# A change to a kernel

A Trainium2 kernel in raw Bass. Each change is traced through the code before it is run; then its result is given, and at the end why.

## The inputs

From the reference program:

~~~python
D_MODEL = 1024
BATCH = 1
SEQ = 256
DEPTH = 2
N_MIXERS = 2
N_SELF_HEADS = 12
N_MEM_HEADS = 4
HEAD_DIM = 64
SELF_WIDTH = N_SELF_HEADS * HEAD_DIM
MEM_WIDTH = N_MEM_HEADS * HEAD_DIM
MIX_WIDTH = SELF_WIDTH + MEM_WIDTH
N_MEM = 256
D_FF = -(-8 * D_MODEL // (3 * 256)) * 256
FOX_Q_BLOCK = 128
MOBA_BLOCK = 256
MOBA_TOPK = 3
MOBA_Q_CHUNK = 32
N_FOX_LAYERS = (DEPTH + 1) // 2
N_MOBA_LAYERS = DEPTH // 2
FOX_PROJ = 3 * SELF_WIDTH + N_SELF_HEADS + MEM_WIDTH
MOBA_PROJ = 3 * SELF_WIDTH + MEM_WIDTH
NEG = -1e30
RMS_EPS = 1e-6
DEPTH_2 = 1
CHUNK = 64
Q_BLOCK = 128
EPS = 1e-6
MLA_HEADS = 8
QK_NOPE = 64
QK_ROPE = 32
QK_HEAD = QK_NOPE + QK_ROPE
V_HEAD = 64
Q_LORA = 256
KV_LORA = 128
ROPE_THETA = 10000.0
LRU_WIDTH = 1024
LRU_BLOCKS = 8
LRU_BW = LRU_WIDTH // LRU_BLOCKS
CONV_WIDTH = 4
LRU_C = 8.0
PEER_HEADS = 8
N_KEYS = 128
N_EXPERTS = N_KEYS * N_KEYS
PEER_DKEY = 256
PEER_HALF = PEER_DKEY // 2
PEER_TOPK = 16
TOKEN_BLOCK = 128
_drawn_inputs = setup_inputs
def setup_inputs(seed=0):
    out = dict(first_inputs(seed))
    for name, value in second_inputs(seed + 1).items():
        if name != "x":
            out[name + "_2"] = value
    return out
def setup_inputs(seed=0):
    import zlib
    import numpy as np
    out = dict(_drawn_inputs(seed))
    spreads = {}
    factors = {'norm_mix': 3.374,
     'norm_mem': 8.0,
     'b_ada_2': 2.693,
     'norm1_g_2': 8.0,
     'q_a_norm_g_2': 8.0,
     'kv_a_norm_g_2': 8.0,
     'q_norm_g_2': 8.0,
     'k_norm_g_2': 8.0,
     'conv_b_2': 5.206,
     'b_rg_2': 30.474,
     'b_ig_2': 21.498,
     'norm2_g_2': 44.634}
    for name, (base, spread) in spreads.items():
        noise = np.random.default_rng([zlib.crc32(name.encode()), seed]).standard_normal(out[name].shape)
        drawn = base * np.exp(spread * noise) if base else spread * noise
        out[name] = __import__('jax').numpy.asarray(drawn.astype(out[name].dtype))
    for name, factor in factors.items():
        out[name] = (out[name] * factor).astype(out[name].dtype)
    return out
~~~

## The kernel

This version passes the check below. Parts that the changes do not touch are left out, as marked.

~~~python
from contextlib import ExitStack
import numpy as np
import concourse.bass as bass
from concourse import mybir
P = 128
T = 256
NB = T // P
D = 1024
KC = D // P
FF = 2816
NF = FF // P
HEADS = 12
ITEMS = 32
DH = 64
QKH = 96
NOPE, ROPE = 64, 32
MH = 8
LAG = 3
RING = 6
ADA_SLOTS = 3
ADA_FF0 = ADA_SLOTS * (NF - 4) // 2
SPLITS = 3
DMAU = 2
EXPK = 16
GROUPS = 16
# ... lines 26 to 32 stand in the diff
LRU_C = 8.0
F32 = mybir.dt.float32
F32R = mybir.dt.float32r
U32 = mybir.dt.uint32
I32 = mybir.dt.int32
ALU = mybir.AluOpType
ACT = mybir.ActivationFunctionType
AXX = mybir.AxisListType.X
LAYER_TILES = [21, 20]
PAIRS = 4
FUSED = (("qm", 0, 0), ("qm", 1, 1), ("q", 0, 1), ("k", 0, 1), ("v", 0, 1), ("v", 1, 0),
         ("q", 1, 1), ("k", 1, 1), ("q", 2, 1), ("k", 2, 1), ("v", 2, 0), ("v", 3, 0),
         ("q", 3, 1), ("k", 3, 1), ("q", 4, 1), ("k", 4, 1), ("v", 4, 0), ("v", 5, 0),
         ("q", 5, 1), ("k", 5, 1), ("wo", 0, 1), ("wo", 1, 1)) + tuple(("wo", c, 0) for c in range(2, KC))
FREE_STEPS = (5, 10, 11, 17)
PAIR_ORDER = (6, 7, 0, 1, 2, 3, 4, 5)
HELD = 3
EARLY = 6
FQ_BANK = 1
NORM_BANK = 3
ROPE_BANK = 6
WARM = 6
STARTING = 13
PROJ_UNITS = [33, 32]
LAYER_AT = [0, PROJ_UNITS[0] + 3 * NF]
FUSED_AT = [LAYER_AT[0] + 5, LAYER_AT[1] + 4]
def stream_order():
    order = []
    for layer in range(2):
        at, gate = LAYER_AT[layer], 1 - layer
        first = {"q": at + 4 + gate, "k": at + 10 + gate, "v": at + 16 + gate, "qm": at + 22 + gate, "wo": at + 24 + gate}
        order += list(range(at, at + 4 + gate))
        order += [first[kind] + c for kind, c, _ in FUSED]
        order += list(range(at + PROJ_UNITS[layer], at + PROJ_UNITS[layer] + 3 * NF))
    order += list(range(LAT_AT, WA_AT))
    order += [WA_AT + 3 * pair for pair in range(4)]
    order += [WA_AT + 3 * pair + 1 + o for pair in range(4) for o in range(2)]
    order += list(range(WO2_AT, N_UNITS))
    return order
def tile_banks(layer):
    names = [("km", 0), ("km", 1), ("vm", 1)] + [("gate", 0)] * (1 - layer)
    names += [(kind, c) for kind, c, _ in FUSED if kind != "v" or c % 2]
    return {name: a % 4 for a, name in enumerate(names)}
# ... lines 76 to 124 left out
CONST = {}
_at = 0
for _name, _n in (("ident", P), ("ones", T), ("causal", T), ("chunked", T), ("dist", T),
                  ("pick", HEADS * P), ("iota", 16), ("freq", 16)):
    CONST[_name] = _at
    _at += _n
N_CONST = _at
def two_blocks(nc, wstream, x_t, mem_t, cols, const, head_gains, c_rows, positions, w_krope, w_uq, w_ukv,
               w_rg, w_ig, sub_keys, w_ada, expert_u, expert_v, out):
    with ExitStack() as ctx:
# ... lines 135 to 141 left out
        ring = sb("ring", [P, RING * D])
# ... lines 143 to 158 left out
        attn = sb("attn", [P, 4 * KC * T])
        QT = attn[:, 0:2048].rearrange("p (c t) -> p c t", c=KC)
        KT = attn[:, 4096:6144].rearrange("p (c t) -> p c t", c=KC)
        V = attn[:, 6144:8192].rearrange("p (b e) -> p b e", b=NB)
        HT = attn[:, 2048:4096].rearrange("p (c t) -> p c t", c=KC)
# ... lines 164 to 167 left out
        late = sb("late", [P, 8192])
        LG = late[:, 4096:6144].rearrange("p (c t) -> p c t", c=KC)
        MN = late[:, 6144:8192].rearrange("p (c t) -> p c t", c=KC)
# ... lines 171 to 178 left out
        ada_parts = [ada[:, 0:D], ada[:, D:2 * D], late[:, 5120:6144]]
# ... lines 180 to 194 left out
        con = sb("con", [P, N_CONST])
        col = sb("col", [P, N_COLS])
        gains = sb("gains", [P, 2, QKH])
        cs = late[:, 4096:5120]
        pos_i = sb("pos_i", [P, NB], I32)
        wkr = sb("wkr", [P, KC, ROPE])
        wuq = latw[:, 0:2 * MH * QKH].rearrange("p (k e) -> p k e", k=2)
        wukv = latw[:, 2 * MH * QKH:]
        HL, = beneath("heads_lo", [P, 1, KC, T])
        wrg = sb("wrg", [P, KC, P])
        wig = sb("wig", [P, KC, P])
        key_split, = beneath("key_split", [P, 1, 2 * D])
        subk = sb("subk", [P, 16, NKEYS])
        RS = sb("RS", [P, T])
        RM = sb("RM", [P, T])
        mod = sb("mod", [P, 48])
        adat = sb("adat", [P, ADA_SLOTS])
        spare = sb("spare", [P, 1])
        blank = sb("blank", [P, P])
        gs1 = sb("gs1", [P, 8])
        gs2 = sb("gs2", [P, 8])
        nmax = sb("nmax", [P, 8])
        ssum = sb("ssum", [P, 8])
        rsum = sb("rsum", [P, 8])
        FY, FG, FT, FQ = (mid[:, a * T:(a + 1) * T] for a in range(16, 20))
        MG = [latw[:, c * T:(c + 1) * T] for c in range(10)]
        MG += [w[:, 2 * c:2 * c + 2, :].rearrange("p c t -> p (c t)") for w in (wrg, wig) for c in range(4)][:6]
        Y = attn[:, 4096:6144].rearrange("p (c t) -> p c t", c=KC)
        DG = soft[:, 0:2 * T]
        two_sums = sb("two_sums", [P, KC, 2])
        roots = sb("roots", [P, 6, NB])
        gsf = sb("gsf", [P, 8])
        lat_shift = sb("lat_shift", [P, 6])
        query_shift = sb("query_shift", [P, 6])
        KR = sb("KR", [P, NB, 2, ROPE])
        ang = sb("ang", [P, 8, 32])
        hs8 = sb("hs8", [P, 4, 16])
        spl = sb("spl", [P, 5, 8])
        QQ = [(ada if j < 8 else latw)[:, (j % 8) * T:(j % 8 + 1) * T] for j in range(16)]
        S = mid[:, 0:4096]
        side = [attn[:, 2048 + a * D:2048 + (a + 1) * D] for a in range(2)]
        side += [late[:, 4096 + a * D:4096 + (a + 1) * D] for a in range(4)]
        side += [mid[:, 2048 + a * D:2048 + (a + 1) * D] for a in range(2)]
        side += [MEM[:, 4 * a:4 * a + 4, :].rearrange("p c t -> p (c t)") for a in range(2)]
# ... lines 239 to 248 stand in the diff
        EQ = soft[:, KC * 2 * (P + 1):KC * 2 * (P + 1) + 2 * T]
        PROD = tk[:, 1536:2048]
        pk_i = sb("pk_i", [P, 112], U32)
        idx = sb("idx", [P, 3, EXPK], U32)
        dot = sb("dot", [P, 2, EXPK])
        gel = sb("gel", [P, 8])
        wts = sb("wts", [P, 8])
        gexp = sb("gexp", [P, 2, 20])
        prob = sb("prob", [P, 2, EXPK])
        best2 = sb("best2", [P, 2, EXPK])
        ident = con[:, CONST["ident"]:CONST["ident"] + P]
        ones = con[:, CONST["ones"]:CONST["ones"] + T]
        causal = con[:, CONST["causal"]:CONST["causal"] + T]
        chunked = con[:, CONST["chunked"]:CONST["chunked"] + T]
        dist = con[:, CONST["dist"]:CONST["dist"] + T]
        iota16 = con[:, CONST["iota"]:CONST["iota"] + 16]
        freq = con[:, CONST["freq"]:CONST["freq"] + 16]
        def colv(name, c=0):
            return col[:, COLS[name] + c:COLS[name] + c + 1]
        PS = ctx.enter_context(nc.psum_tensor("PS", [P, 8, 512], F32))
        H2N = [PS[:, 4 + 2 * b:6 + 2 * b, :].rearrange("p a e -> p (a e)") for b in range(NB)]
        unit_landed = [sem(f"unit_landed{s}") for s in range(RING)]
        units_begun = sem("units_begun")
        hi_ready = sem("hi_ready")
        split_begun = sem("split_begun")
        mh_ready, ml_ready = sem("mh_ready"), sem("ml_ready")
        xh_ready, xl_ready = sem("xh_ready"), sem("xl_ready")
        fh_ready, fl_ready = sem("fh_ready"), sem("fl_ready")
        latent_loaded = sem("latent_loaded")
        blank_set, units_set = sem("blank_set"), sem("units_set")
        mem_landed = sem("mem_landed")
        cols_loaded, x_loaded, setup_loaded = sem("cols_loaded"), sem("x_loaded"), sem("setup_loaded")
        const_loaded = sem("const_loaded")
        ada_landed = [sem(f"ada_landed{s}") for s in range(ADA_SLOTS)]
        ada_used = sem("ada_used")
        x_updated = sem("x_updated")
        tile_for = {"act": sem("tile_for_act"), "vec": sem("tile_for_vec"), "res": sem("tile_for_residual"),
                    "std": sem("sum_for_std")}
        took = {"act": sem("act_took"), "vec": sem("vec_took"), "res": x_updated, "std": sem("std_ready")}
        residual_squared, summed = sem("residual_squared"), sem("summed")
        squared, normed, mem_normed = sem("squared"), sem("normed"), sem("mem_normed")
        vec_step, act_step = sem("vec_step"), sem("act_step")
# ... lines 291 to 322 left out
        row_landed = [sem(f"row_landed{k}") for k in range(SLOTS)]
        h2_ready = sem("h2_ready")
        diag_ready, row_used = sem("diag_ready"), sem("row_used")
# ... lines 326 to 346 left out
        def raw(u):
            return ring[:, (u % RING) * D:(u % RING + 1) * D]
# ... lines 349 to 377 left out
        def _(sp):
# ... lines 379 to 384 left out
            def load(u, a, i=None):
                sp.dma_start(ring[:, (u % RING) * D:(u % RING + 1) * D], unit_rows(a, i)).then_inc(unit_landed[u % RING], 16)
            for layer in range(2):
                at = LAYER_AT[layer]
                for u in range(at, at + PROJ_UNITS[layer]):
# ... lines 390 to 393 left out
                    if u == RING:
                        sp.dma_start(con[:], const).then_inc(const_loaded, 16)
                    if u >= RING:
                        sp.wait_ge(units_begun, u - RING + 1)
                    load(u, order[u])
                at += PROJ_UNITS[layer]
                with sp.Fori(0, 3 * NF // RING) as i:
                    for m in range(RING):
                        sp.wait_ge(units_begun, i * RING + (at + m - RING + 1))
                        load(at + m, at + m, i)
            def load_side(pair):
                for j in range(2 * pair, 2 * pair + 2):
                    sp.dma_start(side[j], unit_rows(order[SPLIT_UNITS + j])).then_inc(query_landed[pair], 16)
            for u in range(LAT_AT, SPLIT_UNITS + 16 - SIDE):
                if u == WL_AT + RING:
                    sp.wait_ge(rec_ready, KC)
                    load_side(3)
                    load_side(4)
                    load_side(1)
                if u == WO2_AT + RING:
                    sp.wait_ge(split_begun, WL_AT + 1)
                    load_side(0)
                if u == SPLIT_UNITS + RING - 1:
                    sp.wait_ge(split_begun, WO2_AT + 1)
                    load_side(2)
                sp.wait_ge(units_begun, u - RING + 1)
                load(u, order[u + SIDE] if u >= SPLIT_UNITS else order[u])
            sp.wait_ge(result_ready, 1)
            sp.dma_start(out[0], XNAT[:, 0, :]).then_inc(stored, 16)
            for g in range(2):
                sp.wait_ge(result_ready, g + 2)
                sp.dma_start(out[1][:, g * 512:(g + 1) * 512], XNAT[:, 1, g * 512:(g + 1) * 512]).then_inc(stored, 16)
            sp.wait_ge(stored, 16 * 3)
        @block.gpsimd
        def _(gp):
            gp.wait_ge(unit_landed[RING - 1], 16)
            for dst, src in ((cs, c_rows), (gains[:], head_gains), (pos_i[:], positions), (wkr[:], w_krope)):
                gp.dma_start(dst, src).then_inc(setup_loaded, 16)
            for s in range(ADA_SLOTS):
                gp.dma_start(ada_parts[s], w_ada[s]).then_inc(ada_landed[s], 16)
            with gp.Fori(1, 48 // ADA_SLOTS) as i:
                for s in range(ADA_SLOTS):
                    gp.wait_ge(ada_used, i * ADA_SLOTS + (s + 1 - ADA_SLOTS))
                    gp.dma_start(ada_parts[s],
                                 w_ada[bass.ds(i * ADA_SLOTS + s, 1)].rearrange("o p e -> (o p) e")).then_inc(ada_landed[s], 16)
            gp.wait_ge(down_done, 2 * NF)
            for dst, src in ((wuq, w_uq), (wukv, w_ukv), (wrg[:], w_rg), (wig[:], w_ig)):
# ... lines 441 to 447 stand in the diff
                    gp.wait_ge(tables_joined, 16 * JOINS)
                    gp.wait_ge(idx_ready, 1)
                elif i == EXPK // 2 or k == 0:
                    gp.wait_ge(idx_ready, n + 2)
                if i in freed_by_query:
                    gp.wait_ge(query_made, freed_by_query[i])
                if i >= SLOTS:
                    gp.wait_ge(row_used, i - SLOTS + 1)
                gp.indirect_dma_start(UV[i % SLOTS], None, expert_uv,
                                      bass.IndirectOffsetOnAxis(ap=idx[:, n % 3, k:k + 1], axis=0)
                                      ).then_inc(row_landed[i % SLOTS], 16)
            for i in range(ROWS):
                row(i)
        @block.tensor
        def _(pe):
            due, one, own = counts()
            free = {}
            made = {"act": 0, "vec": 0, "res": 0, "std": 0}
            unit = [0]
            def begin(bank):
                if bank in free:
                    pe.wait_ge(*free[bank])
            def handed(bank, by):
                made[by] += 1
                free[bank] = (took[by], made[by])
                return 1
            def slot_of(u):
                pe.wait_ge(unit_landed[u % RING], 16 * (u // RING + 1))
                return lambda k: ring[:, (u % RING) * D + k * P:(u % RING) * D + (k + 1) * P]
            def next_unit():
                unit[0] += 1
                return slot_of(unit[0] - 1)
            def tile_T(bank, by, src, waits=None):
                begin(bank)
                w = next_unit()
                for k in range(KC):
                    if waits is not None:
                        pe.wait_ge(waits, due(waits))
                    mm = pe.matmul(PS[:, bank, 0:T], w(k), src[:, k, :], start=(k == 0), stop=(k == KC - 1))
                    if k == 0:
                        mm.then_inc(units_begun, 1)
                mm.then_inc(tile_for[by], handed(bank, by))
            def split_T(out, u, i, xh, xl, hi_waits=None, lo_waits=None):
# ... lines 491 to 509 left out
            def pair_half(bank, u, half, x):
# ... lines 511 to 515 left out
                for b in range(NB):
                    for q in range(4):
                        k = 4 * half + q
                        whi, wlo = (w[:, q * T:(q + 1) * T] for w in (hi_of(u), lo_of(u)))
                        for x, w in ((xh, whi), (xh, wlo), (xl, whi)):
                            first = b == 0 and q == 0 and w is whi and x is xh
                            mm = pe.matmul(PS[:, bank, b * T:(b + 1) * T], x[:, k, b * P:(b + 1) * P], w,
                                           start=first and half == 0, stop=(k == KC - 1 and x is xl), skip_group_check=True)
                            if first:
# ... lines 525 to 539 left out
            def keep_busy(times, bank=6):
                for _ in range(times):
                    pe.matmul(PS[:, bank, 0:T], ident, ones, start=True, stop=True)
            def transpose_tile(bank, by, parts):
                begin(bank)
                for q, (src, m, n) in enumerate(parts):
                    mm = pe.transpose(PS[0:n, bank, q * P:q * P + m], src, ident[0:m, 0:m])
                mm.then_inc(tile_for[by], handed(bank, by))
            def group_scores(layer, g):
# ... lines 549 to 567 left out
                for hh, r in enumerate(rows):
                    if fox:
                        c0 = CONST["pick"] + (2 * pair + hh) * P
                        mm = pe.matmul(PS[:, 4 + hh, 0:nk], con[r, c0:c0 + P], FT[r, 0:nk], start=False, stop=True)
                        mm.then_inc(scores_ready, 1)
            def group_turn(layer, g):
# ... lines 574 to 579 left out
                for hh in range(2):
                    for kc in range(nk // P):
                        mm = pe.transpose(out[:, hh, kc * P:(kc + 1) * P], probs[:, hh, kc * P:(kc + 1) * P], ident)
# ... lines 583 to 603 left out
            def out_part(bank, u, chunks, first=False, last=False, signal=False):
                pe.wait_ge(hi_ready, u + 1)
                for w, heads in ((hi_of(u), HH), (lo_of(u), HH), (hi_of(u), HL)):
                    if first is False:
                        pe.wait_ge(units_begun, u + 1)
                    for k in chunks:
                        mm = pe.matmul(PS[:, bank, 0:T], w[:, k * P:(k + 1) * P], heads[:, k, :],
                                       start=first, stop=last and heads is HL and k == chunks[-1], skip_group_check=True)
                        if signal:
                            mm.then_inc(split_begun, 1)
                        first = signal = False
                return mm
            pair_taken = {}
            def first_block(layer):
# ... lines 618 to 637 left out
                for s, (kind, c, _) in enumerate(FUSED[:-KC]):
# ... lines 639 to 652 left out
                    if layer == 0 and (kind, c) == ("v", 0):
                        pe.wait_ge(fcum_ready, due(fcum_ready))
                        begin(FQ_BANK)
                        for b in range(NB):
                            mm = pe.transpose(PS[:, FQ_BANK, b * P:(b + 1) * P], FT[:, b * P:(b + 1) * P], ident)
# ... lines 658 to 661 left out
                for c in range(HELD):
# ... lines 663 to 666 left out
                    out_part(bank["wo", c], u, PAIR_ORDER[:EARLY], first=True, signal=c == 0)
# ... lines 668 to 675 left out
                out_part(bank["wo", HELD], out_at + HELD, PAIR_ORDER[:EARLY], first=True)
                pe.wait_ge(heads_lo, base + 16)
                for c in range(HELD + 1):
                    mm = out_part(bank["wo", c], out_at + c, PAIR_ORDER[7 if c < HELD else EARLY:], last=True, signal=c > 0)
                    mm.then_inc(tile_for["res"], handed(bank["wo", c], "res"))
                for c in range(HELD + 1, KC):
                    u = out_at + c
                    begin(bank["wo", c])
                    mm = out_part(bank["wo", c], u, PAIR_ORDER, first=True, last=True, signal=True)
                    mm.then_inc(tile_for["res"], handed(bank["wo", c], "res"))
            def feed_forward(layer):
# ... lines 687 to 702 left out
                def down(f, par, u, i, first=False, last=False):
# ... lines 704 to 707 left out
                    for o in range(KC):
                        out_o = PS[:, 4 + o // 2, (o % 2) * T:(o % 2 + 1) * T]
                        whi, wlo = (w[:, o * P:(o + 1) * P] for w in (hi_of(u), lo_of(u)))
                        mm = pe.matmul(out_o, whi, FH[:, par, :], start=first and o % 2 == 0, stop=False,
# ... lines 712 to 715 left out
                        mm = pe.matmul(out_o, whi, FL[:, par, :], start=False, stop=last, skip_group_check=True)
                        if last and o % 2 and o < KC - 1:
# ... lines 718 to 724 left out
                down(0, 0, u + 4, None, first=True)
# ... lines 726 to 730 left out
                with pe.Fori(0, (NF - 4) // 2) as i:
# ... lines 732 to 735 left out
                down(NF - 1, (NF - 1) % 2, u, None, last=True)
# ... lines 737 to 844 left out
            for c in range(KC):
# ... lines 846 to 848 left out
                pe.matmul(PS[:, at, 0:T], wrg[:, c, :], XC[:, c, :], start=True, stop=True)
                mm = pe.matmul(PS[:, at, T:2 * T], wig[:, c, :], XC[:, c, :], start=True, stop=True)
# ... lines 851 to 899 left out
                                       QQ[j][:, b * P:(b + 1) * P], subk[:, j, :], start=True, stop=True)
                mm.then_inc(tile_for["act"], handed(bank, "act"))
            def query(j):
                at = 2 + j % 2
                begin(at)
                if j < SIDE:
                    pe.wait_ge(query_landed[j // 2], 16 * 2)
                    w = side[j]
                else:
                    u = SPLIT_UNITS + j - SIDE
                    pe.wait_ge(unit_landed[u % RING], 16 * (u // RING + 1))
                    w = raw(u)
                for k in range(KC):
                    mm = pe.matmul(PS[:, at, 0:T], w[:, k * P:(k + 1) * P], XN[:, k, :], start=(k == 0), stop=(k == KC - 1))
                mm.then_inc(tile_for["act"], handed(at, "act"))
            def early_query(j, b):
                at = early_bank(j, b)
                begin(at)
                pe.wait_ge(query_landed[j // 2], 16 * 2)
                pe.wait_ge(shift_set, 1)
                for k in range(KC):
                    if j == 0 and b == 0:
                        pe.wait_ge(gained, due(gained))
                    x = (XU[:, k, 0, :], XU[:, k, 1, 0:P])[b] if j < 2 else XU[:, k, :, :]
                    n = (P + 1, P)[b] if j < 2 else 2 * P + 2
                    mm = pe.matmul(PS[:, at, 0:n], side[j][:, k * P:(k + 1) * P], x, start=(k == 0), stop=(k == KC - 1))
                mm.then_inc(query_made, handed(at, "act"))
                return made["act"]
            def scores_of(h):
                pe.wait_ge(took["act"], made["act"])
                key_scores(h, 6 + h % 2)
            def natural_h2(b):
                for g in range(2):
                    begin(4 + 2 * b + g)
                    for c in range(4):
                        mm = pe.transpose(PS[:, 4 + 2 * b + g, c * P:(c + 1) * P],
                                          XN[:, 4 * g + c, b * P:(b + 1) * P], ident)
                    mm.then_inc(h2_ready, 1)
            def weigh(i):
                n, k = i // EXPK, i % EXPK
                b = n // 8
                pe.wait_ge(row_landed[i % SLOTS], 16 * (i // SLOTS + 1))
                pe.wait_ge(diag_ready, i + 1)
# ... lines 943 to 949 stand in the diff
                mm.then_inc(row_used, 1)
            early_query(0, 0)
            chunk_sum(7)
            taken = early_query(1, 0)
            pe.wait_ge(keys_loaded, 16)
            pe.wait_ge(took["act"], taken)
            key_scores(0, 6, range(0, 1))
            early_query(0, 1)
            taken = early_query(1, 1)
            early_query(2, 0)
            early_query(3, 0)
            pe.wait_ge(normed, due(normed, KC))
            natural_h2(0)
            pe.wait_ge(took["act"], taken)
            key_scores(0, 6, range(1, 2))
            pe.wait_ge(took["act"], taken + 2)
            key_scores(1, 7)
            early_query(4, 0)
            weigh(0)
            taken = early_query(5, 0)
            for i in range(1, EARLY_ROWS):
                weigh(i)
# ... lines 972 to 985 stand in the diff
                        weigh(n * EXPK + k)
                    if k in QUERY_AT:
                        query(2 * (n + 3) + QUERY_AT.index(k))
                    if k == SCORES_AT:
# ... lines 990 to 998 stand in the diff
                    q = NATURAL_AT.index(k)
                    if q == 0:
                        pe.wait_ge(dot_ready, ROWS // 2)
                    transpose_tile(4 + q % 2, "act",
                                   [(X[:, 4 * (q % 2) + c, (q // 2) * P:(q // 2 + 1) * P], P, P) for c in range(4)])
                if k in GATE_AT:
                    g = GATE_AT.index(k)
                    pe.wait_ge(g2diag, KC)
# ... lines 1007 to 1015 stand in the diff
            act.dma_start(MEM[:], mem_t).then_inc(mem_landed, 16)
            act.dma_start(col[:], cols).then_inc(cols_loaded, 16)
            act.dma_start(X[:], x_t).then_inc(x_loaded, 16)
            act.wait_ge(blank_set, 1)
            joined = [0]
            def join_rows(i=None, m=0):
                c = joined[0] if i is None else m
                table, half = ((expert_u, slice(0, D)), (expert_v, slice(D, 2 * D)))[c % 2]
                if i is None:
                    rows = slice(c // 2 * JOIN_ROWS, (c // 2 + 1) * JOIN_ROWS)
                    joined[0] += 1
                else:
                    rows = bass.ds(i * JOIN_ROWS + joined[0] // 2 * JOIN_ROWS, JOIN_ROWS)
                act.dma_start(expert_uv[rows, half], table[rows, :]).then_inc(tables_joined, 16)
            def squares(src, chunks=KC, updated=None, dst=SQ):
                for c in range(chunks):
                    if updated is not None:
                        act.wait_ge(updated, due(updated))
                    act.activation(dst[:, c, :], src[:, c, :], ACT.Square).then_inc(squared, 1)
            def early_table(func):
                act.activation(spare[:, 0:1], col[:, 0:1], func)
            def std(bank, width, dst=RS):
                act.wait_ge(tile_for["std"], due(tile_for["std"]))
                act.activation(dst[:], PS[:, bank, 0:T], ACT.Sqrt, bias=EPS, scale=1.0 / width).then_inc(took["std"], 1)
            def split_hi(u, i=None):
                if u >= SPLIT_UNITS:
                    return
                v = 16 * (u // RING + 1)
                act.wait_ge(unit_landed[u % RING], v if i is None else i * 16 + v)
                if u >= SPLITS and not fills_wait(u):
                    act.wait_ge(split_begun, u - 1 if i is None else i * RING + (u - 1))
                act.activation(hi_of(u), raw(u), ACT.Copy).then_inc(hi_ready, 1)
            def chunks_hi(dst, src, s, done, chunks=range(KC)):
                for c in chunks:
                    act.wait_ge(s, due(s))
                    act.activation(dst[:, c, :], src[:, c, :], ACT.Copy).then_inc(done, 1)
            def take(dst, src, func=ACT.Copy, **kw):
                act.wait_ge(tile_for["act"], due(tile_for["act"]))
                act.activation(dst, src, func, **kw).then_inc(took["act"], one(took["act"]))
            def group_exps(layer, g):
                pair, b = groups[layer][g]
                nk, base = keys_of(pair, b), group_base[layer]
# ... lines 1058 to 1066 left out
            def group_turned(layer, g):
# ... lines 1068 to 1072 left out
                act.activation(two(PT, g, nk), halves(6, nk), ACT.Copy).then_inc(pt_copied, 1)
            def group_heads(layer, g):
                pair, b = groups[layer][g]
                act.wait_ge(pv_done, group_base[layer] + g + 1)
                act.activation(HH[:, pair, b * P:(b + 1) * P], PS[:, 7, 0:P], ACT.Copy).then_inc(heads_ready, 1)
            def forget_gate():
# ... lines 1079 to 1081 left out
                act.activation(FG[:], FG[:], ACT.Exp, scale=-1.0).then_inc(act_step, one(act_step))
                act.wait_ge(lam_ready, 1)
                act.activation(spl[:, 1, :], spl[:, 0, :], ACT.Exp, scale=-1.0).then_inc(act_step, one(act_step))
# ... lines 1085 to 1087 left out
            def first_block(layer):
# ... lines 1089 to 1111 left out
                for s, (kind, c, _) in enumerate(FUSED[:-KC]):
# ... lines 1113 to 1124 left out
                    if kind == "q":
                        take(QT[:, c, :], tile("q", c), scale=DH ** -0.5)
                    elif kind == "qm":
                        take(QT[:, 6 + c, :], tile("qm", c), scale=DH ** -0.5)
# ... lines 1129 to 1150 left out
                for c in range(KC):
# ... lines 1152 to 1154 left out
                    act.activation(XH[:, c, :], X[:, c, :], ACT.Copy, scale=colv(f"norm_ffn{layer}", c)).then_inc(xh_ready, 1)
# ... lines 1156 to 1158 left out
            def feed_forward(layer):
# ... lines 1160 to 1167 left out
                def product_hi(f, par, waits):
# ... lines 1169 to 1171 left out
                    act.activation(FH[:, par, :], FA[:, par, :], ACT.Copy).then_inc(fh_ready, 1)
                u = LAYER_AT[layer] + PROJ_UNITS[layer]
                if layer:
                    act.activation(WKRH, wkr[:, :, :], ACT.Copy).then_inc(rope_hi, 1)
# ... lines 1176 to 1191 left out
                with act.Fori(0, (NF - 4) // 2) as i:
# ... lines 1193 to 1229 left out
            for c in range(KC):
                act.wait_ge(x_updated, due(x_updated))
                act.activation(XGH[:, c, 0:T], X[:, c, :], ACT.Copy, scale=gsf[:, c:c + 1]).then_inc(xh_ready, 1)
# ... lines 1233 to 1236 left out
            act.activation(roots[:, 0, :], PS[:, 3, 0:2 * NB].rearrange("p (b j) -> p b j", b=NB)[:, :, 0], ACT.Sqrt,
                           bias=EPS, scale=1.0 / D).then_inc(root, 1)
            split_hi(LAT_AT + 2)
            act.wait_ge(mean_ready, 1)
            act.activation(roots[:, 3, :], roots[:, 2, :], ACT.Sqrt, bias=EPS, scale=1.0 / D).then_inc(root, 1)
            split_hi(LAT_AT + 3)
            act.wait_ge(spread, 1)
            act.activation(RM[:], PS[:, 4, 0:T], ACT.Copy).then_inc(rs_copied, 1)
# ... lines 1245 to 1249 left out
            act.activation(RS[:], PS[:, 5, 0:T], ACT.Copy).then_inc(rs_copied, 1)
# ... lines 1251 to 1256 left out
            for c in range(KC):
# ... lines 1258 to 1260 left out
                act.activation(XC[:, c, :], PS[:, bank["lx", c], 0:T], ACT.Identity, scale=colv("conv_w", 24 + c),
                               bias=colv("conv_b", c))
                act.activation(LX[:, c, 3:3 + T], PS[:, bank["lx", c], 0:T], ACT.Copy).then_inc(took["act"], one(took["act"]))
# ... lines 1264 to 1275 left out
            for b in range(NB):
                for g in range(2):
                    src = PS[:, bank["ukv", 2 * b + g], 0:512].rearrange("p (h e) -> p h e", h=4)
                    act.wait_ge(tile_for["act"], due(tile_for["act"]))
                    act.activation(QKN[:, 2 + b, g * 384:(g + 1) * 384].rearrange("p (h e) -> p h e", h=4)[:, :, 0:NOPE],
                                   src[:, :, 0:NOPE], ACT.Copy)
                    act.activation(V[:, b, g * T:(g + 1) * T].rearrange("p (h e) -> p h e", h=4),
                                            src[:, :, NOPE:P], ACT.Copy).then_inc(took["act"], one(took["act"]))
            act.wait_ge(took["act"], own(took["act"]))
            act.activation(soft[:, 0:768], QKN[:, 0, :], ACT.Square).then_inc(qk_squared, 1)
            for c in range(KC):
# ... lines 1287 to 1294 left out
                if c == 5:
                    for q in range(4):
                        act.wait_ge(hsq_ready, due(hsq_ready))
                        act.activation(hs8[:, q, 8:16], hs8[:, q, 0:8], ACT.Sqrt, bias=EPS,
                                       scale=1.0 / QKH).then_inc(hstd_ready, 1)
# ... lines 1300 to 1306 left out
            def decays(chunks):
                for c in chunks:
                    act.activation(TH[:, c, :], SQ[:, c, :], ACT.Tanh, scale=spl[:, 2, c:c + 1])
                    act.activation(SQ[:, c, :], SQ[:, c, :], ACT.Exp,
                                   scale=spl[:, 3, c:c + 1]).then_inc(decay_ready, one(decay_ready))
            before, earlier, earliest = None, None, None
            for c in range(16):
# ... lines 1314 to 1323 left out
                take(MG[c], PS[:, bank["merge", c], 0:T], ACT.Tanh, scale=0.5)
                if c < 4:
                    take((QT if c < 2 else KT)[0:QKH, 0:4, (c % 2) * P:(c % 2 + 1) * P],
                         PS[0:QKH, bank["qk", 2 * c], 0:512].rearrange("p (h e) -> p h e", h=4))
                if c == 4:
                    act.wait_ge(one_m_ready, 4)
                    act.activation(TH[:, :, :], TH[:, :, :], ACT.Sqrt).then_inc(root_ready, 1)
                if c >= 9:
                    act.wait_ge(rec_ready, due(rec_ready))
                    act.activation(RECH[:, c - 9, :], XC[:, c - 9, :], ACT.Copy).then_inc(rech_ready, 1)
                now = c - LATE_GROUPS if LATE_GROUPS <= c < LATE_GROUPS + len(groups[2]) else None
                before, earlier, earliest = now, before, earlier
            act.wait_ge(rec_ready, due(rec_ready))
            act.activation(RECH[:, KC - 1, :], XC[:, KC - 1, :], ACT.Copy).then_inc(rech_ready, 1)
            assert joined[0] == JOINS
            for j in range(4):
                split_hi(WA_AT + j + 2)
            for c in range(KC):
                split_hi(WL_AT + c + 2)
                act.wait_ge(y_ready, due(y_ready))
                act.activation(YH[:, c, :], Y[:, c, :], ACT.Copy).then_inc(yh_ready, 1)
            early_table(ACT.Sqrt)
            split_hi(WO2_AT + 2)
            for c in range(KC):
                if c < KC - 1:
                    split_hi(WO2_AT + c + 3)
                act.wait_ge(x_updated, due(x_updated))
                act.activation(SQ[:, c, :], X[:, c, :], ACT.Square).then_inc(residual_squared, 1)
                act.activation(XU[:, c, :, 0:P], X[:, c, :].rearrange("p (b t) -> p b t", b=NB), ACT.Copy,
                               scale=gs2[:, c:c + 1]).then_inc(gained, 1)
            std(7, D)
            def take_query(j):
                take(QQ[j], PS[:, 2 + j % 2, 0:T])
            def take_scores(h):
                take(S[:, h * 512:(h + 1) * 512], PS[:, 6 + h % 2, :])
            def exp_best(n):
                par = n % 2
                act.wait_ge(best_ready, n + 1)
                act.activation(gexp[:, par, 0:EXPK], best2[:, par, :], ACT.Exp, bias=gexp[:, par, 17:18],
                               accum_out=gexp[:, par, 16:17]).then_inc(gexp_ready, 1)
            def weight(i):
                n, k = i // EXPK, i % EXPK
                s = i % 8
                act.wait_ge(dot_ready, i + 1)
                act.activation(gel[:, s:s + 1], dot[:, n % 2, k:k + 1], ACT.Gelu_apprx_tanh).then_inc(gelu_ready, 1)
                if k == 0:
# ... lines 1370 to 1379 stand in the diff
                               bias=query_shift[:, j:j + 1]).then_inc(took["act"], one(took["act"]))
            for j in range(2):
                shift_query(j, slice(0, P), j + 1)
            take(S[:, 0:T], PS[:, 6, 0:T])
            exp_best(0)
            for j in range(2):
                shift_query(j, slice(P, T), j + 3)
            for c in range(KC):
                act.wait_ge(scaled, c + 1)
                act.activation(XN[:, c, :], XN[:, c, :], ACT.Identity, bias=mod[:, 24 + c:25 + c]).then_inc(normed, 1)
            for j in range(2, 4):
                shift_query(j, slice(0, T), j + 3)
            take(S[:, T:2 * T], PS[:, 6, T:2 * T])
            take_scores(1)
            weight(0)
            shift_query(4, slice(0, T), 7)
            for i in range(1, EARLY_ROWS):
                weight(i)
            shift_query(5, slice(0, T), 8)
            take_scores(2)
            for n in range(GROUPS):
                for k in range(EXPK):
                    if n or k >= EARLY_ROWS:
                        weight(n * EXPK + k)
                    if n < 5 and k - 1 in QUERY_AT:
                        take_query(2 * (n + 3) + QUERY_AT.index(k - 1))
                    if n < 5 and k - 1 == SCORES_AT:
                        take_scores(n + 3)
                    if n == 8 and k - 1 in NATURAL_AT:
                        q = NATURAL_AT.index(k - 1)
                        take(XNAT[:, q // 2, (q % 2) * 512:(q % 2 + 1) * 512], PS[:, 4 + q % 2, :])
                    if n == 8 and k - 1 in GATE_AT:
                        g = GATE_AT.index(k - 1)
                        take(G2[:, g * 512:(g + 1) * 512], PS[:, 4 + g, :])
                    if n == 0 and k == 10:
                        exp_best(1)
                    if k == (11 if n else 15) and n + 2 < GROUPS:
                        exp_best(n + 2)
        @block.vector
        def _(ve):
            due, one, own = counts()
            slopes = [2.0 ** (-8.0 * (h + 1) / HEADS) for h in range(HEADS)]
            def invert_rms(dst=RS):
# ... lines 1423 to 1447 left out
            def group_tops(layer, g):
# ... lines 1449 to 1454 left out
                if pair < 6:
                    for hh in range(2):
# ... lines 1457 to 1460 left out
                        elif layer == 0:
                            ins = ve.scalar_tensor_tensor(scores[:, hh, :], src[:, hh, :], FQ[:, b * P + h:b * P + h + 1],
                                                          causal[:, T - nk:T], ALU.add, ALU.add)
# ... lines 1464 to 1585 left out
            def feed_forward(layer):
# ... lines 1587 to 1636 left out
                if layer == 0:
                    with ve.Fori(0, loops) as i:
# ... lines 1639 to 1644 left out
                else:
                    with ve.Fori(0, (48 - ADA_FF0) // ADA_SLOTS) as i:
# ... lines 1647 to 1657 left out
                    with ve.Fori((48 - ADA_FF0) // ADA_SLOTS, loops) as i:
# ... lines 1659 to 1695 left out
            def trig(b, q):
# ... lines 1697 to 1723 left out
                last = ve.tensor_scalar(dst, dst, float(np.nextafter(np.float32(np.pi), np.float32(0))),
                                        -float(np.nextafter(np.float32(np.pi), np.float32(0))), ALU.min, ALU.max)
                if b == NB - 1 and q:
                    last.then_inc(angle_ready, one(angle_ready))
                else:
                    last.then_inc(vec_step, one(vec_step))
# ... lines 1730 to 1808 left out
            for q, r in ((0, 5), (1, 1)):
                for b in range(NB):
                    ins = ve.tensor_scalar(DG[:, q * T + b * P:q * T + (b + 1) * P], ident, roots[:, r, b:b + 1], None, ALU.mult)
# ... lines 1812 to 1976 left out
            def top_part(n, q):
# ... lines 1978 to 2023 left out
                else:
                    decode(n, q - 10, slice(0, EXPK))
# ... lines 2026 to 2067 left out
            def probabilities(n):
# ... lines 2069 to 2071 left out
                if n >= 2:
                    ve.wait_ge(diag_ready, EXPK * (n - 1))
                ve.wait_ge(topk_step, own(topk_step))
                ve.tensor_scalar(prob[:, par, :], gexp[:, par, 0:EXPK], gexp[:, par, 18:19], None,
                                 ALU.mult).then_inc(prob_ready, 1)
            def row_dot(i):
                n, k = i // EXPK, i % EXPK
                row = UV[i % SLOTS][:, 0:D]
                ve.wait_ge(row_landed[i % SLOTS], 16 * (i // SLOTS + 1))
# ... lines 2081 to 2095 left out
            for n in range(GROUPS):
# ... lines 2097 to 2100 left out
                for k in range(EXPK):
                    row_dot(n * EXPK + k)
                    if n == 0 and k == 0:
                        for q in range(6):
                            decode(0, q, slice(8, EXPK))
                    if n == 0 and k in (2, 4):
                        scale_queries(range(4 + k // 4, 5 + k // 4))
                    if n == 0 and 3 <= k < 9:
                        if k == 3:
                            ve.wait_ge(took["act"], SCORES_FROM + 3 * 2)
                        for q in range(3 * (k - 3), min(3 * (k - 2), EXPK)):
                            top_part(1, q)
                    elif n == 0 and k >= 9:
                        if k == 9:
                            ve.wait_ge(took["act"], SCORES_FROM + 3 * 3)
                        for q in range(3 * (k - 9), min(3 * (k - 8), EXPK)):
# ... lines 2117 to 2121 left out
                    if n == 1 and k < KC:
                        ve.tensor_scalar(DGATE[:, k * P:(k + 1) * P], ident, mod[:, 40 + k:41 + k], None,
# ... lines 2124 to 2126 left out
                    if n == 9 and k == 8:
                        ve.wait_ge(took["act"], FINAL_TAKEN)
                        ve.wait_ge(row_used, ROWS // 2)
# ... lines 2130 to 2132 left out
            ve.wait_ge(row_used, ROWS)
# ... lines 2134 to 2181 left out
def _constants():
# ... lines 2183 to 2185 left out
    c[:, CONST["ident"]:CONST["ident"] + P] = np.eye(P)
    c[:, CONST["ones"]:CONST["ones"] + T] = 1.0
    c[:, CONST["causal"]:CONST["causal"] + T] = np.where(k <= q, 0.0, NEG)
    c[:, CONST["chunked"]:CONST["chunked"] + T] = np.where(k // 64 <= q // 64, 0.0, NEG)
    c[:, CONST["dist"]:CONST["dist"] + T] = np.where(k <= q, k - q, NEG)
    for h in range(HEADS):
        for r in (h, DH + h):
            c[r, CONST["pick"] + h * P:CONST["pick"] + (h + 1) * P] = -1.0
    c[:, CONST["iota"]:CONST["iota"] + 16] = np.arange(16)
    power = np.power(np.float32(10000.0), np.arange(0, ROPE, 2, dtype=np.float32) / np.float32(ROPE))
    c[:, CONST["freq"]:CONST["freq"] + 16] = np.float32(1.0) / power.astype(np.float32)
# ... lines 2197 to 2232 left out
~~~

## The check

Each version is built for the chip and then run in the instruction-level simulator with its race detector on. The run must end, and the outputs must be finite and agree with the reference within bounds. A version can fail by a data race, a semaphore race, a deadlock, NaN or inf, wrong values, a read of memory that it has not written, or a refusal by the build. The simulator fills memory that was never written with NaN and refuses most reads of bytes that still belong to an earlier tile. The race detector takes semaphore waits and drains, with what follows from them, as order. Queue order serves between TensorE's matmuls and transposes, except in the row-tile case below; on another engine it does not order a compute instruction's write after an earlier compute instruction's read, whatever the distance. It also counts as data races, when nothing orders them, two engines on one PSUM bank and 32-partition quadrant, reads included; two matmuls from different row tiles of one tiling mode into one bank and quadrant; and two Pool instructions in which different Q7 cores both read or both write the same 16 partitions, the cores being counted from each operand's start partition. A wait on an engine's compute instruction covers its earlier compute instructions. Most reads of SBUF or PSUM bytes last written under another tensor's name are refused, padding included.

## Change 1, to the kernel above

~~~diff
--- before.py
+++ after.py
@@ -26,7 +26,7 @@
 ROWS = GROUPS * EXPK
 JOIN_ROWS = 256
 JOINS = 2 * 128 * 128 // JOIN_ROWS
-SLOTS = 8
+SLOTS = 10
 NKEYS = 128
 NEG = -1e30
 EPS = 1e-6
@@ -239,10 +239,11 @@
         XNAT = ring[:, 0:2048].rearrange("p (b d) -> p b d", b=NB)
         G2 = ring[:, 2048:3072]
         DGATE = soft[:, 4 * T:8 * T]
-        DIAG = wrg[:, :, :]
+        DIAG = [(wrg, wig)[k // 8][:, k % 8, :] for k in range(SLOTS)]
         expert_uv = nc.dram_tensor("expert_uv", (NKEYS * NKEYS, 2 * D), F32).ap()
-        UV = [t[:, 2 * D * s:2 * D * (s + 1)]
-              for t, s in ((attn, 0), (attn, 2), (attn, 3), (late, 0), (late, 1), (attn, 1), (late, 2), (late, 3))]
+        UV = [t[:, 2 * D * s:2 * D * (s + 1)] for t, s in ((attn, 0), (attn, 2), (attn, 3), (late, 0), (late, 1))]
+        UV += [ring[:, 3 * D:5 * D], con[:, CONST["causal"]:CONST["causal"] + 2 * D]]
+        UV += [t[:, 2 * D * s:2 * D * (s + 1)] for t, s in ((attn, 1), (late, 2), (late, 3))]
         tk = SQ[:, :, :].rearrange("p c t -> p (c t)")
         TK2, CAND, CAND2 = (tk[:, a * T:(a + 1) * T] for a in range(1, 4))
         small = tk[:, 1024:1536]
@@ -441,7 +442,7 @@
                 gp.dma_start(dst, src).then_inc(latent_loaded, 16)
             gp.wait_ge(split_begun, WA_AT)
             gp.dma_start(subk[:], sub_keys).then_inc(keys_loaded, 16)
-            freed_by_query = {5: 4, 6: 6, 7: 8}
+            freed_by_query = {7: 4, 8: 6, 9: 8}
             def row(i):
                 n, k = i // EXPK, i % EXPK
                 if i == 0:
@@ -943,7 +944,7 @@
                 for g in range(2):
                     if n % 8 == 0 and k == 0:
                         begin(2 * b + g)
-                    mm = pe.matmul(PS[:, 2 * b + g, :], DIAG[:, i % 8, :], UV[i % SLOTS][:, D + g * 512:D + (g + 1) * 512],
+                    mm = pe.matmul(PS[:, 2 * b + g, :], DIAG[i % SLOTS], UV[i % SLOTS][:, D + g * 512:D + (g + 1) * 512],
                                    start=n % 8 == 0 and k == 0, stop=n % 8 == 7 and k == EXPK - 1, skip_group_check=True)
                     if i == ROWS - 1 and g == 0:
                         mm.then_inc(half_summed, 1)
@@ -972,14 +973,19 @@
             pe.wait_ge(took["act"], taken)
             key_scores(2, 6)
             def weigh_rows(first, last):
-                with pe.Fori(0, (last - first) // SLOTS) as turn:
+                begin_at, end_at = -(-first // SLOTS) * SLOTS, last // SLOTS * SLOTS
+                for i in range(first, begin_at):
+                    weigh(i)
+                with pe.Fori(0, (end_at - begin_at) // SLOTS) as turn:
                     for m in range(SLOTS):
-                        pe.wait_ge(row_landed[m], turn * 16 + 16 * (first // SLOTS + 1))
-                        pe.wait_ge(diag_ready, turn * SLOTS + (first + m + 1))
+                        pe.wait_ge(row_landed[m], turn * 16 + 16 * (begin_at // SLOTS + 1))
+                        pe.wait_ge(diag_ready, turn * SLOTS + (begin_at + m + 1))
                         for g in range(2):
-                            mm = pe.matmul(PS[:, 2 * (first // (8 * EXPK)) + g, :], DIAG[:, m, :],
+                            mm = pe.matmul(PS[:, 2 * (first // (8 * EXPK)) + g, :], DIAG[m],
                                            UV[m][:, D + g * 512:D + (g + 1) * 512], start=False, stop=False, skip_group_check=True)
                         mm.then_inc(row_used, 1)
+                for i in range(end_at, last):
+                    weigh(i)
             for n in range(5):
                 for k in range(EXPK):
                     if n or k >= EARLY_ROWS:
@@ -990,9 +996,8 @@
                         scores_of(n + 3)
             weigh_rows(5 * EXPK, 6 * EXPK)
             natural_h2(1)
-            weigh_rows(6 * EXPK, 8 * EXPK - SLOTS)
-            for i in range(8 * EXPK - SLOTS, 8 * EXPK):
-                weigh(i)
+            weigh_rows(6 * EXPK, 8 * EXPK - 1)
+            weigh(8 * EXPK - 1)
             for k in range(EXPK):
                 weigh(8 * EXPK + k)
                 if k in NATURAL_AT:
@@ -1007,9 +1012,8 @@
                     begin(4 + g)
                     mm = pe.matmul(PS[:, 4 + g, :], ones[:, 0:P], DGATE[:, g * 512:(g + 1) * 512], start=True, stop=True)
                     mm.then_inc(tile_for["act"], handed(4 + g, "act"))
-            weigh_rows(9 * EXPK, ROWS - SLOTS)
-            for i in range(ROWS - SLOTS, ROWS):
-                weigh(i)
+            weigh_rows(9 * EXPK, ROWS - 1)
+            weigh(ROWS - 1)
         @block.scalar
         def _(act):
             due, one, own = counts()
@@ -1370,10 +1374,10 @@
                     act.wait_ge(prob_ready, n + 1)
                 act.wait_ge(gelu_ready, i + 1)
                 act.activation(wts[:, s:s + 1], gel[:, s:s + 1], ACT.Copy, scale=prob[:, n % 2, k:k + 1]).then_inc(w_ready, 1)
-                if i >= 8:
-                    act.wait_ge(row_used, i - 7)
+                if i >= SLOTS:
+                    act.wait_ge(row_used, i - SLOTS + 1)
                 act.wait_ge(w_ready, i + 1)
-                act.activation(DIAG[:, i % 8, :], ident, ACT.Copy, scale=wts[:, s:s + 1]).then_inc(diag_ready, 1)
+                act.activation(DIAG[i % SLOTS], ident, ACT.Copy, scale=wts[:, s:s + 1]).then_inc(diag_ready, 1)
             def shift_query(j, cols, at):
                 act.wait_ge(query_scaled, at)
                 act.activation(QQ[j][:, cols], QQ[j][:, cols], ACT.Identity,
~~~

### Trace

1. Hunks in order.
- SLOTS goes 8 to 10; it sizes `row_landed`, UV and the row recycling.
- DIAG becomes a list of ten [P, P] views: wrg chunks 0–7, then wig chunks 0–1.
- UV gains `ring[:, 3 * D:5 * D]` as slot 5 and a 2048-column part of con as slot 6. attn 1, late 2 and late 3 move to slots 7–9.
- `freed_by_query` is re-keyed to 7, 8, 9.
- `weigh` indexes DIAG by i % SLOTS.
- `weigh_rows` gains a head and a tail outside the loop aligned to ten.
- Two call sites now end one row short, with a single `weigh` after each.
- ScalarE waits `row_used` at i - SLOTS + 1 before rewriting a DIAG slot.

2. Slot arithmetic of `weigh_rows`.
- (80, 96): begin_at 80, end_at 90, one turn, then rows 90–95. In the loop `row_landed[m]` waits 16*(8+1) = 144. `weigh(80)` would ask 16*(80//10+1) = 144, which agrees.
- (96, 127): rows 96–99, two turns for 100–119, then 120–126, and `weigh(127)`. The second turn waits 16 + 16*11 = 192, and row 110 wants 16*12 = 192.
- (144, 255): rows 144–149, ten turns for 150–249, rows 250–254, then 255. The last turn waits 144 + 256 = 400, and row 240 wants 16*25 = 400.

The bank is 2*(first//128): 0 for 80 and 96, 2 for 144. Every row is taken once and `diag_ready` is begin_at + m + 1 plus ten per turn. The counts are right.

3. Can the longer ring of slots deadlock? Row i waits `row_used` at i - 9. PE raises it once per row in order. ScalarE waits the same i - 9 before DIAG i, which needs only rows up to i - 10. At n = 9, k = 8 VectorE waits `row_used` for 128, and rows past that do not stand before PE's 128th. No cycle is added in printed lines.

4. DIAG slots 8 and 9. wig chunks 0–1 are an MG view too (`MG` takes wrg's four pairs, then wig's first two), and PE read wig in the gate matmuls. Those belong to the recurrent and merge stages. DIAG[8] is written by ScalarE after `dot_ready` 9, which VectorE raises after its earlier merge work; a wait on an engine's compute instruction covers its earlier compute instructions. The name stays wig and the operand is F32 [P, 128], as for wrg. PE's reads of slot 8 are covered by `row_used` before row 18 rewrites it. Closed by `act.wait_ge(row_used, i - SLOTS + 1)` and the dot wait.

5. Does ScalarE's looser wait expose `wts`, still eight slots by i % 8? The write of wts[s] at row i follows the read by DIAG at row i - 8 on the same engine, and queue order does not serve there. Between them stands `act.wait_ge(gelu_ready, i + 1)`, on a Gelu issued after that DIAG instruction. It covers the read. Closed without the old wait.

6. Slot 6 in con. Offsets: ident 0, ones 128, causal 384, chunked 640, dist 896, pick 1152, iota 2688, freq 2704. The view is 384 to 2432, so it covers three masks and part of pick; ident, ones and iota16 survive. Masks are read by VectorE in attention, before its `idx_ready`. Pick is read by PE in the first blocks, long behind results VectorE consumed. `gp.wait_ge(idx_ready, 1)` at row 0 therefore orders row 6 after them. Same name, so the reads as con are allowed.

7. The moved slots. attn 1 is side[0] and side[1]; `early_query` for j = 0, 1 with two blocks each makes `query_made` 4, so 7: 4 fits. late 2 holds side[2] and side[3], freed at 6. late 3 holds side[4] and side[5], freed at 8. All three agree with the issue order on PE.

8. Slot 5 in ring. Who else owns ring slots 3 and 4 (columns 3D to 5D) at row 5? The side list has 2 + 4 + 2 + 2 = 10 entries and SP loads five pairs, so SIDE is 10. SP's last loop runs to `SPLIT_UNITS + 16 - SIDE`, six units past SPLIT_UNITS, each through `load(u, order[u + SIDE] ...)` into ring slot u % 6. Six consecutive units fill all six slots, whatever SPLIT_UNITS is modulo 6. So slots 3 and 4 hold the weights of two of queries 10–15.

9. When are they read? `query(j)` takes `w = raw(u)` for j ≥ 10. The call is `query(2 * (n + 3) + QUERY_AT.index(k))` with n up to 4, so j = 10 comes at n = 2 and j = 15 at n = 4, that is PE rows 32 to 79. XNAT and G2 use ring slots 0–2 only from n = 8 on, after these queries.

10. When does row 5 write? The Pool waits in `row` before it are `tables_joined`, `idx_ready` 1, and for i = 5 nothing more: the new `freed_by_query` has no key 5, and 5 < SLOTS. `idx_ready` is about the first top-k, raised long before n = 2. PE itself waits for row 5 to land in `weigh(5)`, before any query of n = 2. So row 5 overwrites the query weights before they are read.

11. Is any order present between SP's loads of these units and the row DMA? SP's load waits `units_begun` only, and its landing is awaited only by `query` on PE (`pe.wait_ge(unit_landed[u % RING], ...)`); `split_hi` returns for u >= SPLIT_UNITS. No printed Pool wait includes that landing. The Trainium skill's DMA page says nothing orders DMAs except the completion semaphore. Two DMA writes to the same bytes are unordered.

12. A later trip as well. For a query read at n = 3 (rows 48–63), row 55 in slot 5 waits only `row_used` 46, which PE raises at row 45. The Pool may write while PE reads `raw(u)`. That is a second unordered pair, write against read.

13. Weighing. The counts, con, DIAG and moved slots hold. Ring slots 3 and 4 are shared by the queries' weights and the gathered rows with no wait between. The unordered accesses stand on every schedule; wrong query values, hence wrong experts, would follow from the same overlap but are met later, at comparison. The forecast is a data race on ring, found when row 5 and the query loads or reads meet.

Verdict before the run: it fails with a data race (chance of passing: 4 in 100).

### Result

The version failed with a data race.

~~~text
RaceCondition: Single-core race (core 0)
WRITE(ring) without proper synchronization with prior op WRITE(ring) that updates unit_landed3 to 688, but this WRITE only waited on unit_landed3 >= 672. Both are SDMA packets (numbered per (queue, engine) ring, over the whole run, in the order their producers registered them): prior is packets on HWDGE queue of SP (qSPDynamicHW) engines 0,1,2,3,4,5,6,7,8,9,10,11,12,13,14,15 (#264 on engine 0); current is packets on SWDGE queue 0 (qPoolDynamic) engines 0,1,2,3,4,5,6,7,8,9,10,11,12,13,14,15 (#62 on engine 0): different DMA queues, and nothing but a waited semaphore orders packets across queues. [cut]
Prior Instruction I-444 :  SP DMACopy wait:S[units_begun]>=250 out=[dt.float32@ring_set+3072:[[6144, 128], [1, 1024]]] in=[dt.float32@wstream_set+34604032:[[2048, 128], [1, 1024]]] queue=qSPDynamicHW mode=Copy oob_is_err=True cce_op=AluOpType.bypass single_packet=False ant_dge_precooked=True  update:S[unit_landed3]+=16
Current Instruction I-530 :  PL DMACopy out=[dt.float32@ring_set+3072:[[6144, 128], [1, 2048]]] in=[dt.float32@expert_uv_set:[[2048, 16384], [1, 2048]], dt.uint32@idx_set+5:[[48, 128], [1, 1]], R[Pool_last_index_528]] queue=qPoolDynamic mode=Copy oob_is_err=True cce_op=AluOpType.bypass single_packet=False ant_dge_precooked=False  update:S[row_landed5]+=16
~~~

## Trying a fix

Steps 8 to 11 found this fault. I-444 is SP's load of unit 255, since 250 = 255 - 6 + 1 and 688 = 16 * 43, into ring columns from 3072. I-530 is Pool's row 5 in slot 5, ordered only after 672, the previous load. Removing both shared owners also cures step 12.

~~~diff
--- before.py
+++ after.py
@@ -244,4 +244,6 @@
         UV = [t[:, 2 * D * s:2 * D * (s + 1)] for t, s in ((attn, 0), (attn, 2), (attn, 3), (late, 0), (late, 1))]
         UV += [ring[:, 3 * D:5 * D], con[:, CONST["causal"]:CONST["causal"] + 2 * D]]
+        query_units = [u for u in range(SPLIT_UNITS, SPLIT_UNITS + RING) if u % RING not in (3, 4)]
+        query_units += [u + RING for u in query_units[:2]]
         UV += [t[:, 2 * D * s:2 * D * (s + 1)] for t, s in ((attn, 1), (late, 2), (late, 3))]
         tk = SQ[:, :, :].rearrange("p c t -> p (c t)")
@@ -418,6 +420,13 @@
                     sp.wait_ge(split_begun, WO2_AT + 1)
                     load_side(2)
-                sp.wait_ge(units_begun, u - RING + 1)
-                load(u, order[u + SIDE] if u >= SPLIT_UNITS else order[u])
+                if u < SPLIT_UNITS:
+                    sp.wait_ge(units_begun, u - RING + 1)
+                    load(u, order[u])
+                elif u in query_units:
+                    sp.wait_ge(units_begun, u - RING + 1)
+                    load(u, order[SPLIT_UNITS + SIDE + query_units.index(u)])
+            sp.wait_ge(row_used, 3 * EXPK)
+            for j in range(4, 6):
+                load(query_units[j], order[SPLIT_UNITS + SIDE + j])
             sp.wait_ge(result_ready, 1)
             sp.dma_start(out[0], XNAT[:, 0, :]).then_inc(stored, 16)
@@ -908,5 +917,5 @@
                     w = side[j]
                 else:
-                    u = SPLIT_UNITS + j - SIDE
+                    u = query_units[j - SIDE]
                     pe.wait_ge(unit_landed[u % RING], 16 * (u // RING + 1))
                     w = raw(u)
~~~

Queries 10 to 13 use ring slots 0, 1, 2 and 5. Queries 14 and 15 reuse the slots of 10 and 11 after `row_used` 48, which follows both reads on PE. The virtual unit numbers keep each `unit_landed` count exact, and rows up to 47 need neither late load, so no cycle appears. Ring columns 3D to 5D then belong to row slot 5 alone. The remaining risk is a hidden race in con, wig or left-out views. Chance of passing: 83 in 100.

The patched version passed the check.

The run confirms that nothing else fails in this version; the patched version was not run on a chip. The patch cures the fault and keeps ten slots, the ring view included. It gives up the early loads for queries 14 and 15, which now wait for `row_used` 48. That count follows the reads of queries 10 and 11 only if `QUERY_AT`, left out, stays below 15, as ScalarE's `k - 1 in QUERY_AT` implies. No other place needs mending.

## Why change 1 failed

The deciding rule, from the message and the Trainium skill's DMA page: across queues only a waited semaphore orders DMA writes. Before the change `UV` held only views of attn and late, so no gathered row touched ring.

A chip would be harmed too. Either write may land last, and rows 15 and 25 use the same slot and must land before PE passes row 31, so the weights would normally be lost before `query` reads them; the chip was not run.

The trace in hindsight. The forecast was right. Steps 8 and 11 decided it: query units fill all six ring slots, and no Pool wait covers their landing.

Step 10 is false in "So row 5 overwrites the query weights before they are read". Nothing orders row 5 after unit 255's load, as step 11 itself says.

SIDE = 10 was inferred from the list of side views, its definition being left out; the source offset agrees, since 34604032 = 132 * 262144 + 1024 fits unit 265 = 255 + 10. Step 12's write against PE's read was not reported; the patched version lacks it, since no query weights use ring slots 3 and 4. Steps 4, 6 and 7, on DIAG, con and the moved slots, rested partly on left-out lines. The patched version keeps them all and passes.

To carry over. When a gather ring is given a view of another loader's buffer, find that loader's last DMA into those bytes and its last reader, and check that the new DMA is ordered after both by semaphore waits of the engine that issues it, directly or through a chain, since DMA queues do not order each other. A wait that covers a reader which itself waited for that landing covers both.
